# A change to a kernel

A Trainium2 kernel in raw Bass. Each change is traced through the code before it is run; then its result is given, and at the end why.

## The inputs

From the reference program:

~~~python
D_MODEL = 2048
BATCH = 1
SEQ = 256
DEPTH = 1
EPS = 1e-6
SSD_WIDTH = D_MODEL // 2
SSD_HEAD_DIM = 64
SSD_HEADS = SSD_WIDTH // SSD_HEAD_DIM
SSD_GROUPS = 2
SSD_STATE = 128
SSD_CONV = 4
SSD_CHUNK = 128
ATT_WIDTH = D_MODEL - SSD_WIDTH
ATT_HEAD_DIM = 128
ATT_HEADS = ATT_WIDTH // ATT_HEAD_DIM
ATT_KV_HEADS = 4
IDX_HEADS = 16
IDX_HEAD_DIM = 64
IDX_TOPK_MAX = 256
Q_BLOCK = 128
D_FF = 4 * D_MODEL
MIX_WIDTH = SSD_WIDTH + ATT_WIDTH
DT_COL_SCALE = 0.1
N_Z = SSD_WIDTH
N_BC = SSD_GROUPS * SSD_STATE
CONV_CH = SSD_WIDTH + 2 * N_BC
N_DT = SSD_HEADS
N_Q = ATT_HEADS * ATT_HEAD_DIM
N_KV = ATT_KV_HEADS * ATT_HEAD_DIM
N_QI = IDX_HEADS * IDX_HEAD_DIM
N_KI = IDX_HEAD_DIM
N_WI = IDX_HEADS
IN_SIZES = (N_Z, CONV_CH, N_DT, N_Q, N_KV, N_KV, N_QI, N_KI, N_WI)
IN_WIDTH = N_Z + CONV_CH + N_DT + N_Q + 2 * N_KV + N_QI + N_KI + N_WI
N_MIXERS = 4
FOX_HEADS = 16
FOX_HEAD_DIM = D_MODEL // FOX_HEADS
LRU_WIDTH = 2688
LRU_BLOCKS = 16
CONV_WIDTH = 4
LRU_C = 8.0
def setup_inputs(seed=0):
    out = dict(first_inputs(seed))
    for name, value in second_inputs(seed + 1).items():
        if name != "x":
            out[name + "_2"] = value
    return out
def setup_inputs(seed=0):
    import zlib
    import numpy as np
    out = dict(_drawn_inputs(seed))
    spreads = {}
    factors = {'conv_b': 6.945,
     'g_ssd': 12.521,
     'g_q': 8.0,
     'g_k': 8.0,
     'g_kidx': 4.6,
     'g_mlp': 3.274,
     'fox_b_f_2': 24.48,
     'norm_g_2': 8.0}
    for name, (base, spread) in spreads.items():
        noise = np.random.default_rng([zlib.crc32(name.encode()), seed]).standard_normal(out[name].shape)
        drawn = base * np.exp(spread * noise) if base else spread * noise
        out[name] = __import__('jax').numpy.asarray(drawn.astype(out[name].dtype))
    for name, factor in factors.items():
        out[name] = (out[name] * factor).astype(out[name].dtype)
    return out
~~~

## The kernel

This version passes the check below. Parts that the changes do not touch are left out, as marked.

~~~python
from contextlib import ExitStack
import concourse.bass as bass
from concourse import mybir
P = 128
TOK = 256
NT = TOK // P
D = 2048
KT = D // P
EPS = 1e-6
NEG = -1e30
SSD_W, HEADS_S, HD_S, GROUPS, STATE, TAPS = 1024, 16, 64, 2, 128, 4
HPG = HEADS_S // GROUPS
# ... lines 13 to 49 left out
def hybrid_then_fox(nc, x, g_mix, w_in, conv_w, conv_b, dt_bias, a_log, d_skip, g_ssd, g_q, g_k,
# ... lines 51 to 53 left out
    with ctx:
# ... lines 55 to 58 left out
        ident = sb("ident", [P, P])
        junk = sb("junk", [P, 512], BF16)
        ssq = sb("ssq", [P, NT, 4])
        gT = sb("gT", [P, 4 * KT])
        rstd = sb("rstd", [P, 6, NT])
# ... lines 64 to 87 left out
        arena = region(arena, [("XHL", [P, KT, 2, TOK], F32R)])
        slots = [P, 3 * SLOT + 4 * 512 + (TURNS - 1) * ASIDE]
        arena = lined_up(region(arena, [("wh", slots, F32R)]))
        X, XHL, TH, TS, TL, wh = (T[n] for n in "X XHL TH TS TL wh".split())
# ... lines 92 to 94 left out
        at = region(arena, [("SM", [P, NT, W_SMALL], F32), ("VB", [P, 3 * HEADS_S + HD_I], F32),
                            ("PR", [PARAMS + 3 * KT, P], F32), ("PC", [P, PARAMS], F32),
# ... lines 97 to 102 left out
        at3 = region(at2, [("XC", [P, CONV_CH // P, TOK], F32)], [("PTm", [P, HEADS_A, 3 * P], F32)],
                     [("GR", [KT, P], F32)])
        low = region(at, [("NHm", [P, KT, W_SMALL], F32R)])
        region(low, [("NRm", [P, KT, W_SMALL], F32)], [("NLm", [P, KT, W_SMALL], F32R)])
# ... lines 107 to 123 left out
        low = region(at, [("NHf", [P, KT, HEADS_F], F32R)])
        region(low, [("NRf", [P, KT, HEADS_F], F32)], [("NLf", [P, KT, HEADS_F], F32R)])
# ... lines 126 to 132 left out
        SM, VB, PR, PC, SQS, DTS, FMm, Um, Vm, MK = (T[n] for n in "SM VB PR PC SQS DTS FMm Um Vm MK".split())
        CB, BM, Y, XD, E, GS, XC, PTm, XDD, ST = (T[n] for n in "CB BM Y XD E GS XC PTm XDD ST".split())
        GR = T["GR"]
        U, Q, K, Z, QI, R, QT, KTt, KI2, KIT = (T[n] for n in "U Q K Z QI R QT KTt KI2 KIT".split())
        SC, WK, GT, EQ, CS, M8, Lm, V = (T[n] for n in "SC WK GT EQ CS M8 Lm V".split())
        HB, FQ, hh, hl, RB, FK, G1, FV, PTf = (T[n] for n in "HB FQ hh hl RB FK G1 FV PTf".split())
        Lf, FS, FB, CT, BT, Uf, ONE = (T[n] for n in "Lf FS FB CT BT Uf ONE".split())
# ... lines 140 to 145 left out
        bank = [ctx.enter_context(nc.psum_tensor(f"bank{i}", [P, 512], F32)) for i in range(8)]
        acc = [[bank[0], bank[1]], [bank[2], bank[3]]]
# ... lines 148 to 150 left out
        lo_ready = sem("lo_ready")
        chunk_used = sem("chunk_used")
# ... lines 153 to 182 left out
        act_order = sem("act_order")
        sum_ready = sem("sum_ready")
        ssq_ready = sem("ssq_ready")
# ... lines 186 to 189 left out
        piece_landed = [sem(f"piece_landed{k}") for k in range(KT)]
# ... lines 191 to 218 left out
        FOX = [("fq", 0), ("fk", D)]
# ... lines 220 to 231 left out
        B_FOX, O_FOX = B_M1 + 2 * B_HALF, O_M1 + O_HALF + O_DOWN[1] + DOWN
        def fox_acc(n):
            return O_FOX + (2 * n - (1 if n else 0) if n <= 8 else 7 + n)
        B_FOUT, O_FOUT = B_FOX + len(FOX), fox_acc(len(FOX))
        B_M2, O_M2 = B_FOUT + DOWN, O_FOUT + DOWN
# ... lines 237 to 243 left out
        PHASES.update((b, (3, 0)) for b in wide_chunks)
# ... lines 245 to 289 left out
        for n in range(8):
            use(("xt", 0, n))
# ... lines 292 to 294 left out
        for m in (1, 2):
            for n in range(8):
                use(("xt", m, n))
# ... lines 298 to 300 left out
        for n in range(8):
            use(("xt", 3, n))
# ... lines 303 to 320 left out
        def wait_emptied(eng, name):
            b, n = uses[name]
            eng.wait_ge(side_free[b], n + 1)
# ... lines 324 to 338 left out
        def _(sp):
            def chunk(w, b, j, k0, col):
                if not (isinstance(b, int) and b == 0):
                    sp.wait_ge(chunk_used, 4 * b + j - 3)
# ... lines 343 to 347 left out
            def half_panels(w, b, col):
                for j in range(4):
                    sp.wait_ge(chunk_used, 4 * b + j - 3)
# ... lines 351 to 357 left out
            def mlp(w_a, w_b, b0, last_gain=None):
                for half in range(2):
# ... lines 360 to 370 left out
                    if half:
                        for i in range(SLOTS):
                            bi, j = b + UP + i // 4, i % 4
                            sp.wait_ge(chunk_used, 4 * bi + j - 3)
# ... lines 375 to 397 left out
            for k in range(KT):
                sp.dma_start(slot(raw, B_WIN, k // 4)[:, k % 4, :], w_in[0][k * P:(k + 1) * P, C_QI:C_QI + 512])\
                  .then_inc(piece_landed[k], 16)
                if k % 2 == 0 and k < KT - 2:
# ... lines 402 to 418 left out
            for n in range(DOWN):
                panel(fox_w_out[0], B_FOUT + n, 0, 512 * n)
# ... lines 421 to 431 left out
        def split(b, j):
            return 4 * b + j - 3
        @block.gpsimd
        def _(pool):
# ... lines 436 to 442 left out
            pool.memset(ident[:, :], 0.0).then_inc(pool_order, 1)
# ... lines 444 to 448 left out
            pool.affine_select(out=ident[:, :], in_=ident[:, :], compare_op=ALU.not_equal, fill=1.0, base=0,
# ... lines 450 to 459 left out
            for i, v in enumerate((g_mlp[0], norm_g[0, 0], norm_g[0, 2])):
                pool.dma_start(PR[PARAMS + KT * i:PARAMS + KT * (i + 1), :], v.rearrange("(k p) -> k p", p=P))\
# ... lines 462 to 466 left out
            pool.wait_ge(chunk_used, 4 * B_FOX)
# ... lines 468 to 493 left out
        def _(act):
# ... lines 495 to 502 left out
            def std(name_in, n_in, name_out, dst, src):
                act.wait_ge(name_in, n_in)
                act.activation(dst, src, ACT.Sqrt).then_inc(name_out, 1)
            def take_quarter(m, q):
                if m == 1:
                    act.wait_ge(chunk_used, 4 * (B_WOUT + DOWN - 1) + q + 1)
                for n in (2 * q, 2 * q + 1):
                    take_pair(m, n)
            def take_pair(m, n):
                wait_full(act, ("xt", m, n))
                for i in range(2):
                    k = 2 * n + i
                    ins = act.activation(XH[:, k, :], side_bank(("xt", m, n))[:, i * TOK:(i + 1) * TOK], ACT.Copy,
                                         scale=gT[:, m * KT + k:m * KT + k + 1])
                ins.then_inc(xh_ready, 1)
            def root(m, n):
                std(var_ready, n, std_ready, rstd[:, m, :], rstd[:, m, :])
# ... lines 520 to 527 left out
            def square_sums(which, q, src):
                act.wait_ge(ssq_ready, 4 * which + q + 1)
                after(act.activation(junk[:, :], src[0], ACT.Square, accum_out=ssq[:, 0, q:q + 1]))
                act.activation(junk[:, :], src[1], ACT.Square, accum_out=ssq[:, 1, q:q + 1]).then_inc(ssq_ready, 1)
            def squares(which, q):
                if which == 2:
                    act.wait_ge(chunk_used, 4 * (B_FOUT + q) + 4)
                    square_sums(which, q, [acc[(O_FOUT + q) % 2][t][:, :] for t in range(NT)])
# ... lines 536 to 549 left out
            def take(kind, o, n, b):
                if kind in ("xbc", "fq", "fk"):
                    return
                act.wait_ge(chunk_used, 4 * b + 4)
                if kind == "k":
                    act.wait_ge(step["conv_done"], 12)
                elif kind == "z" and n == 0:
                    wait_full(act, ("qkt", 5))
                src = acc[o % 2][1]
                rows_root = rstd[:, 0, 1:2]
                if kind == "qi":
                    dst, rows_root = QI[:, 4 * n + 2:4 * n + 4, :].rearrange("p f t -> p (f t)"), 1.0
                elif kind in ("k", "v"):
                    dst = {"k": K, "v": V}[kind][:, 1, :]
                elif kind in ("q", "z"):
                    dst = {"q": Q, "z": Z}[kind][:, 1, 512 * n:512 * n + 512]
                else:
                    dst, rows_root = FV[:, 1, 512 * n:512 * n + 512], rstd[:, 2, 1:2]
# ... lines 568 to 571 left out
            def mlp(b0, o0, u0, which):
# ... lines 573 to 582 left out
                def whole(u, o, b):
                    act.wait_ge(chunk_used, 4 * b + 4)
                    for k in range(2):
                        act.wait_ge(hl_ready, 2 * u + k + 1)
                        act.activation(RB[:, k, :], acc[o % 2][k][:, :], ACT.Relu).then_inc(acc_freed[o % 2][k], 1)
                def part(u, o, b, j):
                    act.wait_ge(chunk_used, 4 * b + j + 1)
                    for k in range(2):
                        act.wait_ge(hl_ready, 2 * u + k + 1)
                        act.activation(RB[:, k, TOK:], acc[o % 2][k][:, TOK:], ACT.Copy).then_inc(part_ready, 1)
# ... lines 593 to 599 left out
                def hidden(j, half, n, b):
# ... lines 601 to 614 left out
                    elif wide:
# ... lines 616 to 623 left out
                for half in range(2):
# ... lines 625 to 630 left out
                    if half:
# ... lines 632 to 637 left out
                        act.wait_ge(chunk_used, after_slot(b + UP, UNITS[-1]))
                        act.activation(RB[:, 0, :], acc[od % 2][0][:, :], ACT.Copy)\
# ... lines 640 to 662 left out
            def first_squares(q):
# ... lines 664 to 670 left out
                if q == 3:
                    ins.then_inc(ssq_ready, 1)
            act.dma_start(GR[:, :], g_mix[0].rearrange("(k p) -> k p", p=P)).then_inc(gmix_landed, 16)
            wait_full(act, "gmix")
            free(act.activation(gT[:, 0:KT], side_bank("gmix")[:, 0:KT], ACT.Copy), "gmix")
# ... lines 676 to 733 left out
            def mix_side(n):
# ... lines 735 to 743 left out
                if n == 6:
                    wait_full(act, "params")
                    act.activation(gT[:, KT:], side_bank("params")[:, PARAMS:PARAMS + 3 * KT], ACT.Copy)\
# ... lines 747 to 808 left out
            def fox_part(n, j):
                acc_o = fox_acc(n) + j // 2
                act.wait_ge(chunk_used, 4 * (B_FOX + n) + j + 1)
                kind, f = FOX[n][0], 4 * (n // 2) + j - 1
                for k in range(2):
                    dst = FQ if kind == "fq" else FK
                    act.activation(dst[:, f + k, :], acc[acc_o % 2][k][:, TOK:], ACT.Copy)\
# ... lines 816 to 845 left out
            def fox_high(n):
                act.wait_ge(chunk_used, 4 * (B_FOUT - 1) + n // 2 + 1)
# ... lines 848 to 860 left out
            def y_high(n):
                wait_full(act, ("yt", n))
                act.activation(XH[:, 2 * n:2 * n + 2, :],
                               side_bank(("yt", n))[:, :].rearrange("p (k t) -> p k t", k=2), ACT.Copy)\
                    .then_inc(xh_ready, 1)
            def o_high(h):
                wait_full(act, ("O", 0, h))
                act.activation(XH[:, 8 + h, :], side_bank(("O", 0, h))[:, 0:TOK], ACT.Copy)\
                   .then_inc(step["oh_ready"], 1)
            y_high(0)
            y_high(1)
            take(*prev)
            hi(B_WOUT, 1)
            y_high(2)
            y_high(3)
            for h in (6, 7):
                attn_pt(0, h, PTm)
            for n in range(DOWN):
                for j in range(4):
                    if n or j >= 2:
                        hi(B_WOUT + n, j)
                    if n == 0 and j >= 2:
                        for h in range(4 * j - 8, 4 * j - 4):
                            o_high(h)
                    if n and j == 2:
                        squares(0, n - 1)
                    if n == DOWN - 1 and j >= 2:
                        take_quarter(1, j - 2)
            late_norm(1, B_M1)
            mlp(B_M1, O_M1, 0, 1)
            late_norm(2, B_FOX)
            seen = {}
            prev = None
            for n, (kind, col) in enumerate(FOX):
                for j in range(4):
                    ahead(hi, B_FOX, 4 * n + j + 1)
                    if j == 0 and prev:
                        take(*prev)
                    fox_side(4 * n + j)
                prev = (kind, fox_acc(n), seen.get(kind, 0), B_FOX + n)
                seen[kind] = seen.get(kind, 0) + 1
            take(*prev)
            attn_pt(1, 15, PTf)
            for h in (9, 10, 11):
                fox_out(h)
            hi(B_FOUT, 1)
            for n in range(2, 6):
                fox_high(n)
            for n in range(DOWN):
                for j in range(4):
                    if n or j >= 2:
                        hi(B_FOUT + n, j)
                    if n == 0 and j >= 2:
                        for h in (2 * j + 8, 2 * j + 9):
                            fox_out(h)
                        fox_high(j + 4)
# ... lines 917 to 922 stand in the diff
            hi(B_M2, 1)
            take_quarter(3, 1)
            take_quarter(3, 2)
            hi(B_M2, 2)
            take_quarter(3, 3)
            mlp(B_M2, O_M2, U_HALF[1], 4)
            for t in range(NT):
                act.wait_ge(tail_summed, t + 1)
                act.activation(junk[:, :], HB[:, t, 1536:], ACT.Square, accum_out=ssq[:, t, 3:4])\
                   .then_inc(tail_squared, 1)
                act.wait_ge(tail_squared, t + 1)
                act.wait_ge(tail_mean, t + 1)
                act.activation(rstd[:, 5, t:t + 1], rstd[:, 5, t:t + 1], ACT.Sqrt).then_inc(tail_root, 1)
        @block.vector
        def _(dve):
            order = [0]
            def after(ins):
                order[0] += 1
                ins.then_inc(dve_order, 1)
                dve.wait_ge(dve_order, order[0])
            def lo(b, j):
                dve.wait_ge(hi_ready, split(b, j))
                dve.tensor_tensor(slot(wl, b, j), slot(raw, b, j), slot(wh, b, j).bitcast(F32), ALU.subtract)\
                   .then_inc(lo_ready, 1)
            def low_xt(name, n, sem_n):
                dve.wait_ge(xh_ready, sem_n)
                bk = side_bank(name)[:, :]
                dst = slice(2 * n, 2 * n + 2)
                ins = dve.tensor_tensor(XL[:, dst, :], bk.rearrange("p (k t) -> p k t", k=2),
                                        XH[:, dst, :].bitcast(F32), ALU.subtract)
                free(ins, name)
            def mean_square(m, n_ssq):
                dve.wait_ge(ssq_ready, n_ssq)
                after(dve.tensor_reduce(rstd[:, m, :], ssq[:, :, :], AX, ALU.add))
                return dve.tensor_scalar(rstd[:, m, :], rstd[:, m, :], 1.0 / D, EPS, ALU.mult, ALU.add)
            def inverse_square(m, n_ssq):
                after(mean_square(m, n_ssq))
                after(dve.reciprocal(rstd[:, m, :], rstd[:, m, :]))
            def inverse_root(m, n):
                dve.wait_ge(std_ready, n)
                dve.reciprocal(rstd[:, m, :], rstd[:, m, :]).then_inc(step["rs_ready"], 1)
                dve.wait_ge(step["rs_ready"], n)
            def low_pair(m, n):
                dve.wait_ge(xh_ready, (0, 12, 20, 36)[m] + n + 1)
                dve.wait_ge(gains_ready, 1)
                for i in range(2):
                    k = 2 * n + i
                    ins = dve.scalar_tensor_tensor(out=XL[:, k, :],
                                                   in0=side_bank(("xt", m, n))[:, i * TOK:(i + 1) * TOK],
                                                   scalar=gT[:, m * KT + k:m * KT + k + 1],
                                                   in1=XH[:, k, :].bitcast(F32), op0=ALU.mult, op1=ALU.subtract)
                free(ins, ("xt", m, n))
            def low_quarter(m, q):
                for n in (2 * q, 2 * q + 1):
                    low_pair(m, n)
            def late_norm(m, b, o):
                lo(b, 0)
                if m == 1:
                    low_quarter(m, 2)
                add_panel(o, b - 1, 3, X, rstd[:, 1, :] if m == 2 else None)
# ... lines 983 to 985 left out
                low_quarter(m, 3)
# ... lines 987 to 1003 left out
            def add_panel(o, b, q, dst, scale=None, first=False):
                dve.wait_ge(chunk_used, 4 * b + 4)
                cols = slice(512 * q, 512 * q + 512)
                for t in range(NT):
                    src = acc[o % 2][t][:, :]
                    if first:
                        ins = dve.tensor_scalar(dst[:, t, cols], src, scale[:, t:t + 1], None, ALU.mult)
                    elif scale is not None:
# ... lines 1012 to 1016 left out
            def take(kind, o, n, b):
                dve.wait_ge(chunk_used, 4 * b + 4)
                if kind == "z" and n == 0:
                    wait_full(dve, ("qkt", 5))
                src = acc[o % 2][0]
                if kind == "qi":
                    dst = QI[:, 4 * n:4 * n + 2, :].rearrange("p f t -> p (f t)")
                elif kind in ("k", "v"):
                    dst = {"k": K, "v": V}[kind][:, 0, :]
                elif kind in ("q", "z"):
                    dst = {"q": Q, "z": Z}[kind][:, 0, 512 * n:512 * n + 512]
                elif kind == "fv":
                    dst = FV[:, 0, 512 * n:512 * n + 512]
                if kind in ("xbc", "fq", "fk"):
# ... lines 1031 to 1033 left out
                    for k in range(2):
                        f = slice(4 * n + 2 * k, 4 * n + 2 * k + 2)
                        dst = U[:, f, TAPS - 1:] if kind == "xbc" else {"fq": FQ, "fk": FK}[kind][:, f, :]
                        src = acc[o % 2][k][:, :].rearrange("p (f t) -> p f t", f=2)
# ... lines 1038 to 1040 left out
                elif kind == "qi":
                    dve.tensor_copy(dst, src[:, :]).then_inc(acc_freed[o % 2][0], 1)
                else:
                    c = rstd[:, 2 if kind == "fv" else 0, 0:1]
                    dve.tensor_scalar(dst, src[:, 0:dst.shape[1]], c, None, ALU.mult)\
                       .then_inc(acc_freed[o % 2][0], 1)
            def attn_logits(a, h, L, M, st):
# ... lines 1048 to 1053 left out
                bk, s0 = side_bank(("S", a, h)), 4 * (h % 4)
                for t in range(NT):
                    ins = dve.tensor_tensor_reduce(L[:, h % L.shape[1], ctr(t)], bk[:, ctr(t)], M[:, ctr(t)], 1.0,
# ... lines 1057 to 1074 left out
            def mlp(b0, o0, u0, dst, m):
                scale = rstd[:, m, :]
                def square(u, o, wide):
                    for k in range(2):
# ... lines 1079 to 1081 left out
                        else:
                            dve.wait_ge(hl_ready, 2 * u + k + 1)
                            dve.wait_ge(part_ready, 2 * (u - u // U_HALF[1] - (1 if u % U_HALF[1] else 0)) + k + 1)
                            dve.tensor_tensor(RB[:, k, 0:TOK], acc[o % 2][k][:, 0:TOK], RB[:, k, TOK:], ALU.add)\
# ... lines 1086 to 1139 left out
                def pair_slot(b, s):
# ... lines 1141 to 1148 left out
                    dve.wait_ge(chunk_used, after_slot(b, UNITS[i - 1]) if i else 4 * b)
# ... lines 1150 to 1164 left out
                def products(b, o):
                    r0, r1 = RB[:, 0, :], RB[:, 1, :]
                    q6, q7, p5 = acc[o % 2][1], acc[(o + 1) % 2][0], acc[(o + 1) % 2][1]
                    c = 6 * (m // 3)
                    dve.wait_ge(chunk_used, after_slot(b, UNITS[-1]))
# ... lines 1170 to 1183 left out
                def direct(b):
                    c = 6 * (m // 3)
                    dve.wait_ge(chunk_used, 4 * (b + 4))
# ... lines 1187 to 1196 left out
                for half in range(2):
# ... lines 1198 to 1212 left out
                    for n in range(2 * half, DOWN):
                        for j in range(8):
# ... lines 1215 to 1220 left out
                            elif n > 0 and j == 1:
# ... lines 1222 to 1225 left out
                            if half == 1 and j in ((5, 7) if n == 2 else (5,)):
                                q = (n - 2) * 2 + j // 2 - 2
                                if m == 1:
                                    low_quarter(2, q)
# ... lines 1230 to 1247 left out
            def narrow_rows(m):
                wait_full(dve, ("narrow_rows", m))
                w = FTT.shape[0] if m else SMT.shape[0]
                for t in range(NT):
                    dst = FS[:, 0, t * w:(t + 1) * w] if m else SM[:, t, :]
                    ins = dve.tensor_scalar(dst, side_bank(("narrow_rows", m))[:, t * w:(t + 1) * w],
                                            rstd[:, m, t:t + 1], None, ALU.mult)
                free(ins, ("narrow_rows", m))
                wait_emptied(dve, ("narrow_rows", m))
            def index_keys():
# ... lines 1258 to 1264 left out
                for t in range(NT):
                    w_i = SM[:, t, HD_I:W_KW]
                    after(dve.tensor_scalar(w_i, w_i, rstd[:, 0, t:t + 1], HEADS_I ** -0.5 * HD_I ** -0.5,
# ... lines 1268 to 1504 left out
            def fox_part(n, j):
# ... lines 1506 to 1508 left out
                for k in range(2):
                    dve.wait_ge(step["fqk_part"], 4 * n - 4 + j - 1 + k + 1)
                    dve.tensor_tensor(dst[:, f + k, :], acc[acc_o % 2][k][:, 0:TOK], dst[:, f + k, :], ALU.add)\
# ... lines 1512 to 1542 left out
            for n in range(8):
                for i in range(2):
                    k = 2 * n + i
                    dve.wait_ge(xh_ready, n + 1)
                    ins = dve.scalar_tensor_tensor(out=XL[:, k, :],
                                                   in0=side_bank(("xt", 0, n))[:, i * TOK:(i + 1) * TOK],
                                                   scalar=gT[:, k:k + 1], in1=XH[:, k, :].bitcast(F32),
                                                   op0=ALU.mult, op1=ALU.subtract)
                    if i == 0:
                        ins.then_inc(opening_low, 1)
                    else:
                        free(ins, ("xt", 0, n))
                    if k:
                        piece(k)
            seen = {}
            prev = None
            for n, (kind, col) in enumerate(WIN):
                for j in range(4):
                    ahead(lo, B_WIN, 4 * n + j + 1)
                    if prev and j == (1 if prev[0] == "z" else 0):
                        take(*prev)
                    mix_side(4 * n + j)
                prev = (kind, O_WIN + n, seen.get(kind, 0), B_WIN + n)
                seen[kind] = seen.get(kind, 0) + 1
            dve.wait_ge(step["y_std"], 1)
            after(dve.reciprocal(SQS[:, 60:64], SQS[:, 60:64]))
            dve.wait_ge(gs_landed, 16)
            gated_norm(0)
            gated_norm(1)
            for h in (6, 7):
                attn_probs(0, h, Lm, SQS[:, 64:80])
            low_xt(("yt", 0), 0, 9)
            low_xt(("yt", 1), 1, 10)
            take(*prev)
            lo(B_WOUT, 1)
            low_xt(("yt", 2), 2, 11)
            low_xt(("yt", 3), 3, 12)
            for n in range(DOWN):
                for j in range(4):
                    if n or j >= 2:
                        lo(B_WOUT + n, j)
                    if n == 0 and j >= 2:
                        for h in range(4 * j - 8, 4 * j - 4):
                            attn_low(h)
                    if n and j == 1:
                        add_panel(O_WOUT + n - 1, B_WOUT + n - 1, n - 1, X)
                        summed(O_WOUT + n - 1)
                    if n == DOWN - 1 and j >= 2:
                        low_quarter(1, j - 2)
            late_norm(1, B_M1, O_WOUT + 3)
            for k in range(2):
                dve.memset(RB[:, k, :], 0.0).then_inc(hl_ready, 1)
            mlp(B_M1, O_M1, 0, X, 1)
            late_norm(2, B_FOX, O_FOX - 1)
            seen = {}
            prev = None
            for n, (kind, col) in enumerate(FOX):
                for j in range(4):
                    ahead(lo, B_FOX, 4 * n + j + 1)
                    if n == 1 and j == 0:
                        columns_factor()
                    fox_side(4 * n + j)
                    if j == 0 and prev and not 2 <= n <= 8:
                        take(*prev)
                prev = (kind, fox_acc(n), seen.get(kind, 0), B_FOX + n)
# ... lines 1608 to 1614 stand in the diff
                    dve.tensor_tensor(HB[:, t, cols], acc[o % 2][t][:, :], G1[:, cols], ALU.mult)\
                       .then_inc(acc_freed[o % 2][t], 1)
            def fox_added(q):
                cols, o = slice(512 * q, 512 * q + 512), O_FOUT + q
                for t in range(NT):
                    dve.wait_ge(acc_freed[o % 2][t], o // 2 + 1)
                for t in range(NT):
                    ins = dve.scalar_tensor_tensor(out=X[:, t, cols], in0=HB[:, t, cols],
                                                   scalar=rstd[:, 4, t:t + 1], in1=X[:, t, cols],
                                                   op0=ALU.mult, op1=ALU.add)
                ins.then_inc(sum_ready, 1)
            def last_gain(q):
                dve.wait_ge(ssq_ready, 18 + q)
                dve.wait_ge(g_landed, 16)
                cols = slice(512 * q, 512 * q + 512)
                for t in range(NT):
                    ins = dve.tensor_tensor(HB[:, t, cols], HB[:, t, cols], G[:, cols], ALU.mult)
                ins.then_inc(step["hb_gained"], 1)
            attn_probs(1, 15, Lf, FST)
            take(*prev)
            lo(B_FOUT, 1)
            for n in range(2, 6):
                fox_low(n)
            for n in range(DOWN):
                for j in range(4):
                    if n or j >= 2:
                        lo(B_FOUT + n, j)
                    if n == 0 and j >= 2:
                        fox_low(j + 4)
# ... lines 1644 to 1655 stand in the diff
            fox_added(3)
            low_quarter(3, 2)
            lo(B_M2, 2)
            low_quarter(3, 3)
            mlp(B_M2, O_M2, U_HALF[1], HB, 3)
            o = O_M2 + O_HALF + O_DOWN[1] + DOWN - 1
            tail = slice(1536, 2048)
            for t in range(NT):
                if t == 0:
                    dve.wait_ge(first_tokens, 1)
                else:
                    dve.wait_ge(chunk_used, 4 * B_END)
                dve.scalar_tensor_tensor(out=HB[:, t, tail], in0=acc[o % 2][t][:, :], scalar=rstd[:, 3, t:t + 1],
                                         in1=HB[:, t, tail], op0=ALU.mult, op1=ALU.add).then_inc(tail_summed, 1)
                mine = rstd[:, 5, t:t + 1]
                dve.wait_ge(ssq_ready, 20)
                dve.wait_ge(tail_squared, t + 1)
                after(dve.tensor_reduce(mine, ssq[:, t, :], AX, ALU.add))
                dve.tensor_scalar(mine, mine, 1.0 / D, EPS, ALU.mult, ALU.add).then_inc(tail_mean, 1)
                dve.wait_ge(tail_summed, t + 1)
                dve.tensor_tensor(HB[:, t, tail], HB[:, t, tail], G[:, tail], ALU.mult)\
                   .then_inc(step["hb_gained"], 1)
                dve.wait_ge(tail_root, t + 1)
                dve.reciprocal(mine, mine).then_inc(tail_inverse, 1)
                dve.wait_ge(tail_inverse, t + 1)
                dve.wait_ge(x_back, 64)
                dve.wait_ge(step["hb_gained"], 4 + t)
                for q in range(4):
                    cols = slice(512 * q, 512 * q + 512)
                    dve.scalar_tensor_tensor(out=X[:, t, cols], in0=HB[:, t, cols], scalar=mine,
                                             in1=X[:, t, cols], op0=ALU.mult, op1=ALU.add).then_inc(x_final, 1)
        @block.tensor
        def _(pe):
            def acc_wait(o, n=None):
                n = o // 2 if n is None else n
                if not (isinstance(n, int) and n == 0):
                    for t in range(2):
                        pe.wait_ge(acc_freed[o % 2][t], n)
            def rows(b, j, o_par, first, last, k0, h=XH, l=XL, tokens=range(NT), used=chunk_used):
                pe.wait_ge(lo_ready, split(b, j))
                for kk in range(4):
                    for t in tokens:
                        o = acc[o_par][t][:, :]
                        sh, sl = (z[:, k0 + kk, t * P:(t + 1) * P] for z in (h, l))
                        mh, ml = (slot(z, b, j)[:, kk, :] for z in (wh, wl))
                        pe.matmul(o, sh, mh, start=first and kk == 0, stop=False)
                        pe.matmul(o, sh, ml, start=False, stop=False)
                        mm = pe.matmul(o, sl, mh, start=False, stop=last and kk == 3)
                if used is not None:
                    mm.then_inc(used, 1)
            def cols(b, j, o_par, first, last, k0):
                pe.wait_ge(lo_ready, split(b, j))
                for kk in range(4):
                    mm = k_tile(b, j, kk, o_par, first and kk == 0, last and kk == 3, k0 + kk)
                mm.then_inc(chunk_used, 1)
            def half_cols(b, o):
                for j in range(4):
                    x, e = o + j // 2, j % 2
                    if e == 0:
                        acc_wait(x)
                    pe.wait_ge(lo_ready, split(b, j))
                    for kk in range(8):
                        k = 8 * e + kk
                        at = 256 * (kk % 2)
                        for f in range(2):
                            bk = acc[x % 2][f]
                            sh, sl = (slot(z, b, j)[:, kk // 2, at + f * P:at + (f + 1) * P] for z in (wh, wl))
                            pe.matmul(bk[:, :].rearrange("p (s t) -> p s t", s=2), sh, XHL[:, k, :, :],
                                      start=k == 0, stop=False, skip_group_check=True)
                            mm = pe.matmul(bk[:, 0:TOK], sl, XH[:, k, :], start=False, stop=k == KT - 1,
                                           skip_group_check=True)
                    mm.then_inc(chunk_used, 1)
                    yield j
            def k_tile(b, j, kk, o_par, first, last, k):
                for f in range(4):
                    o = acc[o_par][f // 2][:, TOK * (f % 2):TOK * (f % 2 + 1)]
                    sh, sl = (slot(z, b, j)[:, kk, f * P:(f + 1) * P] for z in (wh, wl))
                    mh, ml = XH[:, k, :], XL[:, k, :]
                    pe.matmul(o, sh, mh, start=first and f % 2 == 0, stop=False, skip_group_check=True)
# ... lines 1735 to 1743 stand in the diff
            def opening_panel():
                warm(6)
                fill("gmix")
                warm(6)
                turn_first(0)
                warm(6)
                for k in range(KT):
                    if k % 2:
                        wait_emptied(pe, ("xt", 0, k // 2))
                    else:
                        pe.wait_ge(opening_low, k // 2 + 1)
                    pe.wait_ge(piece_low, k + 1)
                    mm = k_tile(B_WIN, k // 4, k % 4, O_WIN % 2, k == 0, k == KT - 1, k)
                    if k % 4 == 3:
                        mm.then_inc(chunk_used, 1)
                    if k == 0 or k % 2 and k < KT - 3:
                        turn_first(k // 2 + (2 if k else 1))
            def turn_quarter(m, q):
                pe.wait_ge(sum_ready, 4 * (m - 1) + q + 1)
                for n in (2 * q, 2 * q + 1):
                    turn_pair(m, n)
            def turn_pair(m, n):
                wait_free(pe, ("xt", m, n))
                bk = side_bank(("xt", m, n))
                for i in range(4):
                    k, t = 2 * n + i // 2, i % 2
# ... lines 1770 to 1790 stand in the diff
                    if form is cols:
                        cols(b, j, o % 2, j == 0, j == 3, 4 * j)
                    else:
                        rows(b, j, o % 2, j == 0, j == 3, 4 * j)
                    side_work(plan, slot + j)
            def three(bk, a, w, first=False, last=False):
                pe.matmul(bk[:, :], a[0], w[0], start=first, stop=False)
                pe.matmul(bk[:, :], a[0], w[1], start=False, stop=False)
                return pe.matmul(bk[:, :], a[1], w[0], start=False, stop=last)
            def eight(b, s):
                j = s % 4
                pe.wait_ge(lo_ready, split(b + s // 4, j))
                for k in range(2):
                    for t in range(NT):
                        a = [z[:, 2 * s + k, t * P:(t + 1) * P] for z in (hh, hl)]
                        for c in range(2):
                            mm = three(side[2 * t + c], a, [slot(z, b + s // 4, j)[:, 2 * k + c, :] for z in (wh, wl)],
                                       s == 0 and k == 0, s == SLOTS - 1 and k == 1)
                mm.then_inc(chunk_used, 1)
            def seven(m, b, s, o):
                j, i = s % 4, UNITS.index(s)
                cs, ch, cl = combos(m, i)
                n, first, last = unit(m, i), i == 0, i == NU - 1
                w11, w_right, w21, w22 = ([slot(z, b + s // 4, j)[:, q, :] for z in (wh, wl)] for q in range(4))
                t1, t2, t4 = ([z[:, q, :] for z in (TH, TL)] for q in range(3))
                s1, s2, s3, s4 = ([z[:, q, :] for z in (ch, cl)] for q in range(4))
                a11, a12 = ([z[:, 2 * s + k, 0:P] for z in (hh, hl)] for k in range(2))
                a22 = [z[:, 2 * s + 1, P:2 * P] for z in (hh, hl)]
                p1, q6, q7, p5 = acc[o % 2][0], acc[o % 2][1], acc[(o + 1) % 2][0], acc[(o + 1) % 2][1]
                pe.wait_ge(lo_ready, split(b + s // 4, j))
                three(p1, a11, w11, first, last)
                three(side[0], a12, w21)
                pe.wait_ge(comb_low, n + 1)
                three(side[1], s4, w22)
                three(q7, s3, w_right, first, last)
                pe.wait_ge(mixed_low, n + 1)
                three(p5, s1, t1, first, last)
                three(q6, s2, t2, first, last)
                three(side[2], a22, t4).then_inc(chunk_used, 1)
            def mlp(m, b0, o0, u0):
# ... lines 1831 to 1837 stand in the diff
                                pass
                    if half:
                        for s in range(SLOTS):
                            pe.wait_ge(hl_ready, 2 * (u + s) + 2)
                            if s == UNITS[0]:
                                acc_wait(o + O_DOWN[1])
                                acc_wait(o + O_DOWN[1] + 1)
                            if s in UNITS:
                                seven(m, b + UP, s, o + O_DOWN[1])
                            else:
                                eight(b + UP, s)
                    for n in range(2 * half, DOWN):
                        on = o + O_DOWN[half] + n
                        acc_wait(on)
                        for j in range(8):
                            if n == 0:
                                pe.wait_ge(hl_ready, 2 * (u + up_acc(half, j + 1)) + 2)
                            if m == 3 and half == 1 and n == DOWN - 1 and j > 5:
                                continue
                            rows(b + UP + 2 * n + j // 4, j % 4, on % 2, j == 0, j == 7, 4 * j, hh, hl)
                            if half == 1 and m == 1 and j in ((3, 5) if n == 2 else (3,)):
                                turn_quarter(2, (n - 2) * 2 + j // 2 - 1)
                if m == 3:
                    rows(B_END - 1, 2, on % 2, False, False, 24, hh, hl, [0], None)
                    rows(B_END - 1, 3, on % 2, False, True, 28, hh, hl, [0], first_tokens)
                    rows(B_END - 1, 2, on % 2, False, False, 24, hh, hl, [1])
                    rows(B_END - 1, 3, on % 2, False, True, 28, hh, hl, [1])
            def attn_scores(a, h):
                bk = side_bank(("S", a, h))
                q, k = (FQ[:, h, :], FK[:, h, :]) if a else (QT[:, h, :], KTt[:, h // (HEADS_A // KV_A), :])
                for t in range(NT):
                    mm = pe.matmul(bk[:, ctr(t)], q[:, t * P:(t + 1) * P], k[:, 0:(t + 1) * P],
                                   start=True, stop=True)
                return mm
            def attn_turn(a, h, L):
                pe.wait_ge(step["probs_ready"], a * HEADS_A + h + 1)
                bk = side_bank(("PT", a, h))
                for i in range(3):
                    mm = pe.transpose(bk[:, i * P:(i + 1) * P], L[:, h % L.shape[1], i * P:(i + 1) * P], ident[:, :])
                return mm
            def attn_values(a, h, PT):
                wait_emptied(pe, ("PT", a, h))
                o = fox_acc(8 + h // 4) if a else (O_WIN + 10)
                if not a or h % 4 == 0:
                    for t in range(NT):
                        pe.wait_ge(acc_freed[o % 2][t], o // 2 + 1)
                bk = side_bank(("O", a, h))
                vs = FV if a else V
                kv = h if a else h // (HEADS_A // KV_A)
                c = slice(kv * HD, (kv + 1) * HD)
                pe.matmul(bk[:, 0:TOK], vs[:, 0, c], PT[:, h, 0:TOK], start=True, stop=False)
                return pe.matmul(bk[:, P:TOK], vs[:, 1, c], PT[:, h, TOK:3 * P], start=False, stop=True)
            def index_scores(g):
                t, per, hs = score_heads(g)
                for i in range(per):
                    h, width = hs[i], P * (t + 1)
                    p0 = HD_I * (h % 2)
# ... lines 1895 to 1898 left out
            def turn4(name, blocks):
                for i, blk in enumerate(blocks):
                    mm = pe.transpose(side_bank(name)[:, i * P:(i + 1) * P], blk, ident[:, :])
                return mm
            def fill(name):
                wait_free(pe, name)
                bk = side_bank(name)
                kind = name if isinstance(name, str) else name[0]
                if kind == "gmix":
                    pe.wait_ge(gmix_landed, 16)
                    mm = pe.transpose(bk[:, 0:KT], GR[:, :], ident[0:KT, 0:KT])
                elif kind == "narrow":
# ... lines 1911 to 1913 left out
                    o = bk[0:h.shape[2], 0:TOK]
                    for k in range(KT):
                        pe.matmul(o, h[:, k, :], XH[:, k, :], start=k == 0, stop=False)
                        pe.matmul(o, h[:, k, :], XL[:, k, :], start=False, stop=False)
                        mm = pe.matmul(o, l[:, k, :], XH[:, k, :], start=False, stop=k == KT - 1)
                elif kind == "narrow_rows":
# ... lines 1920 to 1923 left out
                    for t in range(NT):
                        mm = pe.transpose(bk[:, t * w:(t + 1) * w], src[:, t * P:(t + 1) * P], ident[0:w, 0:w])
                elif kind == "rbc":
                    pe.wait_ge(step["rs_ready"], 1 if name[1] == 0 else 2)
                    for t in range(NT):
                        mm = pe.matmul(bk[:, t * P:(t + 1) * P], rstd[:, name[1], t:t + 1].broadcast_to([P, P]),
                                       ident[:, :], start=True, stop=True)
                elif kind == "params":
                    pe.wait_ge(vec_landed, 16 * 11)
                    n = PARAMS + 3 * KT
                    mm = pe.transpose(bk[:, 0:n], PR[:, :], ident[0:n, 0:n])
                elif kind == "ki":
                    pe.wait_ge(step["ki_rows"], 4)
                    mm = turn4(name, [KI2[:, t, :] for t in range(NT)])
                elif kind == "score":
# ... lines 1939 to 1941 left out
                elif kind == "cum":
# ... lines 1943 to 1946 left out
                    pe.matmul(bk[:, 0:16], Um[:, :], adt, start=True, stop=True)
                    mm = pe.matmul(bk[:, 16:32], Vm[:, :], adt, start=True, stop=True)
                elif kind == "seg":
                    c, n = name[1:]
                    pe.wait_ge(step["decay_in"], c + 1)
                    mm = pe.matmul(bk[:, :], Vm[:, :], E[:, 4 * n:4 * n + 4, :].rearrange("p h l -> p (h l)"),
                                   start=True, stop=True)
                elif kind == "xst":
# ... lines 1955 to 1958 left out
                elif kind == "cb":
                    for c in range(NT):
                        for g in range(GROUPS):
                            tk = slice(c * P, (c + 1) * P)
                            mm = pe.matmul(bk[:, (2 * c + g) * P:(2 * c + g + 1) * P],
                                           XC[:, 8 + g, tk], XC[:, 10 + g, tk], start=True, stop=True)
                elif kind == "state":
# ... lines 1966 to 1968 left out
                    mm = pe.matmul(bk[:, :], BM[:, 0, g * STATE:(g + 1) * STATE], XDD[:, 512 * g:512 * g + 512],
                                   start=True, stop=True)
                elif kind == "diag":
# ... lines 1972 to 1974 left out
                    for i in range(HPG):
                        h = HPG * g + i
                        mm = pe.matmul(bk[:, i * HD_S:(i + 1) * HD_S], E[:, h, :],
                                       XD[:, c, h * HD_S:(h + 1) * HD_S], start=True, stop=True)
                elif kind == "off":
                    g = name[1]
                    wait_emptied(pe, ("state", g))
                    mm = pe.matmul(bk[:, :], XC[:, 10 + g, P:2 * P], ST[:, g, :], start=True, stop=True)
                elif kind == "qkt":
# ... lines 1984 to 1987 left out
                elif kind == "yt":
# ... lines 1989 to 1991 left out
                elif kind == "S":
# ... lines 1993 to 1998 left out
                    elif h == 0:
# ... lines 2000 to 2002 left out
                elif kind == "PT":
                    mm = attn_turn(name[1], name[2], Lf if name[1] else Lm)
                elif kind == "O":
                    mm = attn_values(name[1], name[2], PTf if name[1] else PTm)
                else:
# ... lines 2008 to 2010 left out
                    pe.matmul(bk[0:HEADS_F, 0:P], first, Uf[:, :], start=True, stop=True)
                    pe.matmul(bk[0:HEADS_F, P:TOK], first, ONE[:, :], start=True, stop=False)
                    mm = pe.matmul(bk[0:HEADS_F, P:TOK], second, Uf[:, :], start=False, stop=True)
# ... lines 2014 to 2023 left out
            acc_wait(O_WOUT)
            for j in range(4):
                if j == 1:
                    side_work(MIX_AT, 45)
                elif j > 1:
# ... lines 2029 to 2033 left out
            for n in range(1, DOWN):
                acc_wait(O_WOUT + n)
                for j in range(4):
                    rows(B_WOUT + n, j, (O_WOUT + n) % 2, j == 0, j == 3, 4 * j)
                    if n == DOWN - 1 and j < 3:
                        turn_quarter(1, j)
            mlp(1, B_M1, O_M1, 0)
            first_panel(cols, 2, B_FOX, O_FOX, FOX_AT)
            for n, (kind, col) in enumerate(FOX):
# ... lines 2043 to 2045 left out
                elif n:
                    panel(rows, B_FOX + n, fox_acc(n), FOX_AT, 4 * n)
            acc_wait(O_FOUT)
            for j in range(4):
                pe.wait_ge(step["fl_ready"], 2 * j + 2)
                rows(B_FOUT, j, O_FOUT % 2, j == 0, j == 3, 4 * j)
                if j < 2:
                    side_work(FOX_AT, 48 + j)
            for n in range(1, DOWN):
                panel(rows, B_FOUT + n, O_FOUT + n)
# ... lines 2056 to 2073 left out
~~~

## The check

Each version is built for the chip and then run in the instruction-level simulator with its race detector on. The run must end, and the outputs must be finite and agree with the reference within bounds. A version can fail by a data race, a semaphore race, a deadlock, NaN or inf, wrong values, a read of memory that it has not written, or a refusal by the build. The simulator fills memory that was never written with NaN and refuses most reads of bytes that still belong to an earlier tile. The race detector takes semaphore waits and drains, with what follows from them, as order. Queue order serves between TensorE's matmuls and transposes, except in the row-tile case below; on another engine it does not order a compute instruction's write after an earlier compute instruction's read, whatever the distance. It also counts as data races, when nothing orders them, two engines on one PSUM bank and 32-partition quadrant, reads included; two matmuls from different row tiles of one tiling mode into one bank and quadrant; and two Pool instructions in which different Q7 cores both read or both write the same 16 partitions, the cores being counted from each operand's start partition. A wait on an engine's compute instruction covers its earlier compute instructions. Most reads of SBUF or PSUM bytes last written under another tensor's name are refused, padding included.

## Change 1, to the kernel above

~~~diff
--- before.py
+++ after.py
@@ -917,6 +917,7 @@
                     if n and j == 1:
                         squares(2, n - 1)
             hi(B_M2, 0)
+            act.activation(rstd[:, 5, :], rstd[:, 2, :], ACT.Sqrt)
             squares(2, 3)
             root(4, 3)
             take_quarter(3, 0)
@@ -1608,7 +1609,10 @@
                 seen[kind] = seen.get(kind, 0) + 1
             def fox_panel(q):
                 cols, o = slice(512 * q, 512 * q + 512), O_FOUT + q
-                dve.wait_ge(ssq_ready, 10 + q)
+                if q < 3:
+                    dve.wait_ge(ssq_ready, 10 + q)
+                else:
+                    dve.wait_ge(chunk_used, 4 * (B_FOUT + q) + 4)
                 if q == 0:
                     dve.wait_ge(g1_landed, 16)
                 for t in range(NT):
@@ -1644,12 +1648,12 @@
                     if n and j == 1:
                         fox_panel(n - 1)
             lo(B_M2, 0)
+            fox_panel(3)
             mean_square(4, 13).then_inc(var_ready, 1)
-            fox_panel(3)
             inverse_root(4, 3)
             fox_added(0)
+            low_quarter(3, 0)
             fox_added(1)
-            low_quarter(3, 0)
             lo(B_M2, 1)
             low_quarter(3, 1)
             fox_added(2)
@@ -1735,9 +1739,9 @@
                     pe.matmul(o, sh, ml, start=False, stop=False, skip_group_check=True)
                     mm = pe.matmul(o, sl, mh, start=False, stop=last, skip_group_check=True)
                 return mm
-            def warm(n):
+            def warm(n, bk=acc[1][1]):
                 for i in range(n):
-                    pe.transpose(acc[1][1][:, 0:P], ident[:, :], ident[:, :])
+                    pe.transpose(bk[:, 0:P], ident[:, :], ident[:, :])
             def turn_first(n):
                 pe.wait_ge(x_landed[n], 16)
                 turn_pair(0, n)
@@ -1770,21 +1774,29 @@
                     mm = pe.transpose(bk[:, i * P:(i + 1) * P], X[:, t, k * P:(k + 1) * P], ident[:, :])
                 full(mm, ("xt", m, n))
             def first_panel(form, m, b, o, plan={}):
-                late = m in (1, 2)
-                if not late:
-                    turn_quarter(m, 0)
-                    turn_quarter(m, 1)
                 for j in range(4):
                     if j == 0:
                         acc_wait(o)
                     wait_emptied(pe, ("xt", m, 2 * j))
                     wait_emptied(pe, ("xt", m, 2 * j + 1))
                     form(b, j, o % 2, j == 0, j == 3, 4 * j)
-                    if late and j == 1:
+                    if j == 1:
                         turn_quarter(m, 3)
-                    if not late and j < 2:
-                        turn_quarter(m, j + 2)
                     side_work(plan, j)
+            def normed_panel(m, b, o):
+                acc_wait(o)
+                warm(30, acc[o % 2][1])
+                turn_quarter(m, 0)
+                for k in range(KT):
+                    if k % 2 == 0:
+                        wait_emptied(pe, ("xt", m, k // 2))
+                    if k % 4 == 0:
+                        pe.wait_ge(lo_ready, split(b, k // 4))
+                    mm = k_tile(b, k // 4, k % 4, o % 2, k == 0, k == KT - 1, k)
+                    if k % 4 == 3:
+                        mm.then_inc(chunk_used, 1)
+                    if k % 4 == 1 and k < 12:
+                        turn_quarter(m, k // 4 + 1)
             def panel(form, b, o, plan={}, slot=0):
                 acc_wait(o)
                 for j in range(4):
@@ -1831,7 +1843,9 @@
                 for half in range(2):
                     b, o, u = b0 + half * B_HALF, o0 + half * O_HALF, u0 + half * U_HALF[0]
                     for n in range(UP):
-                        if half == 0 and n == 0:
+                        if half == 0 and n == 0 and m == 3:
+                            normed_panel(m, b, o)
+                        elif half == 0 and n == 0:
                             first_panel(cols, m, b, o)
                         else:
                             for j in half_cols(b + n, o + up_acc(half, n)):
~~~

### Trace

1. Hunks in diff order.
 - ACT: a new Sqrt from `rstd[:, 2, :]` to `rstd[:, 5, :]`, between `hi(B_M2, 0)` and `squares(2, 3)`; no semaphore.
 - DVE `fox_panel`: for q = 3 the wait on `ssq_ready` 13 becomes a wait on `chunk_used`; the banks are `acc[(O_FOUT + 3) % 2]`.
 - DVE order: `fox_panel(3)` now precedes `mean_square(4, 13)`; `low_quarter(3, 0)` now precedes `fox_added(1)`.
 - PE `warm`: gains a bank argument, with the old bank as default.
 - PE `first_panel`: loses its branch for m outside (1, 2); new `normed_panel` with warm transposes, turns and k tiles.
 - PE `mlp`: m == 3 calls `normed_panel`.

2. The new Sqrt. Its output `rstd[:, 5, :]` is [128, 2] FP32 in SBUF, legal for ScalarE. The next printed writer of plane 5 is the DVE tail, `after(dve.tensor_reduce(mine, ...))`, behind `dve.wait_ge(tail_squared, t + 1)`. That semaphore is raised by a later ACT compute instruction, and a wait on a compute instruction covers its engine's earlier compute instructions, so the two writes are ordered. Its input, plane 2, was already used by ACT as `rstd[:, 2, 1:2]` in `take` for "fv"; `inverse_root(2, ...)` writes it long before. The result is overwritten before it is used. Nothing fails on the printed lines.

3. `ssq_ready` values. `first_squares` at q == 3 gives 1. `square_sums(which, q)` waits for 4*which + q + 1 and adds one. For which = 2: q = 0 waits 9 and leaves 10; q = 1 leaves 11; q = 2 leaves 12; q = 3 waits 12 and leaves 13. The old wait `10 + q` therefore meant that ACT had finished the squares of the same panel q: 10, 11, 12, 13. For q = 0 to 2 this still stands.

4. What does ACT read in `squares(2, 3)`? `act.wait_ge(chunk_used, 4 * (B_FOUT + q) + 4)`, then `square_sums(which, q, [acc[(O_FOUT + q) % 2][t][:, :] for t in range(NT)])`. The sources are the two PSUM banks of the accumulator pair with parity (O_FOUT + 3) % 2, all 128 partitions, first t = 0, then t = 1. The last one raises `ssq_ready` to 13.

5. What does DVE read in `fox_panel(3)`? `dve.tensor_tensor(HB[:, t, cols], acc[o % 2][t][:, :], G1[:, cols], ALU.mult)` with `o = O_FOUT + 3`: the same two banks, the same partitions. Its wait is now `chunk_used >= 4 * (B_FOUT + 3) + 4`, exactly the value that ACT waits for. Both engines are released by the same PE matmul.

6. Is there another order between them? DVE's preceding instruction is `lo(B_M2, 0)`, which waits `hi_ready` at split(B_M2, 0). That is raised by ACT's `hi(B_M2, 0)`, which stands before the Sqrt and before `squares(2, 3)` in ACT's queue, so it covers neither square. The previous `fox_panel(2)` waited for `ssq_ready` 12, which covers `squares(2, 2)` only. `mean_square(4, 13)` does wait for 13, but it now stands after `fox_panel(3)`. In the other direction, `squares(2, 3)` waits on `ssq_ready` 12, raised by ACT itself, and on `chunk_used`, raised by PE; `fox_panel(3)` raises only `acc_freed`, which ACT does not wait on here. The `g1_landed` wait belongs to q == 0. So nothing orders the two engines' reads.

7. Does a pair of reads matter? The Trainium skill's PSUM page says that ScalarE and VectorE on one bank and quadrant at once raise `PSUM_COLLISION`, reads against reads included, with wrong data for colliding readers. The check counts it as a data race too. ACT reads bank t = 0 first and so does DVE, so they overlap in practice as well: ACT has a Sqrt ahead of it, and DVE a subtraction.

8. A second effect of the same wait: `fox_panel(3)` raises `acc_freed` of that pair, and before this change that implied ACT had finished reading. Now PE's `acc_wait` for O_M2 + 1 may pass on DVE alone. PE first does `normed_panel`, whose `turn_quarter(3, 0)` needs `fox_added(0)`, which follows `inverse_root(4, 3)` and hence `ssq_ready` 13. That dependence closes this effect.

9. Can the new PE order hang? `turn_quarter(3, 0)` waits `sum_ready` 4*2 + 0 + 1 = 9, from `fox_added(0)`. At k = 0 `wait_emptied` of ("xt", 3, 0) needs `low_quarter(3, 0)`, now next on DVE, fed by ACT's `take_quarter(3, 0)`. At k = 1 PE turns quarter 1, needing 10 from `fox_added(1)`, which needs no PE step. At k = 4 `lo(B_M2, 1)` and `low_quarter(3, 1)` serve; at k = 5 quarter 2 needs 11 from `fox_added(2)`. At k = 8, `low_quarter(3, 2)` and `lo(B_M2, 2)` come before `low_quarter(3, 3)`; at k = 9 quarter 3 needs 12 from `fox_added(3)`, already issued. At k = 12, chunk 3's split comes from `mlp`, whose lines are left out. No cycle appears.

10. Warm transposes: `acc_wait(o)` precedes `warm(30, acc[o % 2][1])`, and o = O_M2 = O_FOUT + 4 has the parity of O_FOUT + 2, whose DVE panel waited for `ssq_ready` 12. ACT and DVE have left that bank. At k = 0, f = 0 and 2 start each bank afresh, so the transposed identity is overwritten.

11. Weighing: the hang question, the Sqrt and the warm bank close. The open fault is ACT's `squares(2, 3)` against DVE's `fox_panel(3)` on the same two PSUM banks, unordered on every schedule. The values would probably still agree in simulation, but the race detector is forecast to report the bank conflict first.

Verdict before the run: it fails with a data race (chance of passing: 4 in 100).

### Result

The version failed with a data race.

~~~text
PsumBankConflict: PSUM bank conflict (core 0): Activation READ(bank0) and the earlier DVE READ(bank0) both use PSUM bank 0, partitions 0-31, and nothing orders them: the earlier instruction is DVE instruction #1095 and engine Activation is only synchronized with DVE instructions through #1093.
Prior Instruction I-5385 : DVE TensorTensor wait:S[chunk_used]>=252 out=[dt.float32@HB_108_set+1536:[[4096, 128], [1, 512]]] in=[dt.float32@bank0_set:[[512, 128], [1, 512]], dt.float32@G1_116_set+1536:[[2048, 128], [1, 512]]] op=AluOpType.mult  update:S[acc_freed00]++1
Current Instruction I-2577 : ACT Activation wait:S[ssq_ready]>=12 out=[dt.bfloat16@junk_set:[[512, 128], [1, 512]], dt.float32@ssq_set+3:[[8, 128], [1, 1]]] in=[dt.float32@bank0_set:[[512, 128], [1, 512]], 0, 1, 0] func=ActivationFunctionType.Square  update:S[act_order]++1
~~~

## Trying a fix

Steps 4 to 6 of the trace found this fault. DVE's TensorTensor behind `chunk_used` 252 is `fox_panel(3)`; ACT's Square behind `ssq_ready` 12 is `squares(2, 3)`. Both read bank 0, and ACT knows DVE only through #1093, not #1095. Restoring `ssq_ready` 13 orders them.

~~~diff
--- before.py
+++ after.py
@@ -1610,8 +1610,5 @@
             def fox_panel(q):
                 cols, o = slice(512 * q, 512 * q + 512), O_FOUT + q
-                if q < 3:
-                    dve.wait_ge(ssq_ready, 10 + q)
-                else:
-                    dve.wait_ge(chunk_used, 4 * (B_FOUT + q) + 4)
+                dve.wait_ge(ssq_ready, 10 + q)
                 if q == 0:
                     dve.wait_ge(g1_landed, 16)
~~~

`ssq_ready` reaches 13 only when ACT's second square of panel 3 ends, so both banks are free of ACT before DVE reads. ACT's squares wait on nothing that `fox_panel(3)` raises, so no cycle arises. The moved `fox_panel(3)`, the early Sqrt, the warm transposes and `normed_panel` stay. The remaining risk is a hidden fault in those parts, chiefly around chunk 3 and the left-out `mlp` lines; the printed waits show none. Chance of passing: 90 in 100.

The patched version passed the check.

The patched version passed, which confirms that the restored wait removes the conflict without a deadlock or wrong values in the check; it was not run on a chip. The patch cures the fault: ACT's second square of panel 3 now completes before DVE reads either bank. It gives up the change's early release on `chunk_used`, but `fox_panel(3)` still precedes `mean_square(4, 13)`. No other printed place needs the mend.

## Why change 1 failed

The deciding rule, in the check's text and on the Trainium skill's PSUM page, is that two engines on one bank and 32-partition quadrant conflict, reads included. Before the change, the `ssq_ready` wait in `fox_panel` kept DVE behind ACT's squares for all four panels.

A chip is exposed: the skill reports ScalarE and VectorE reads overlapping on one bank raising `PSUM_COLLISION`, with mostly wrong data for the readers. Actual overlap of this pair on a chip: not run.

The trace in hindsight. The trace's forecast was right. Steps 5 and 6 decided it.

Step 9 is false in "`fox_added(1)`, which needs no PE step": on DVE it now follows `low_quarter(3, 0)`, whose `xh_ready` wait depends on PE's turn of quarter 0. PE has issued that turn by k = 1, so there is still no cycle.

Step 9's chunk 3 and the writer of plane 2 in step 2 rest on left-out lines. Step 7's "so they overlap in practice as well" does not follow from the order in which each engine takes the banks; it is a guess, as are step 11's agreeing values. The patched version leaves the Sqrt, the warm transposes and `normed_panel` untouched, and its pass settles those doubts for the check.

To carry over. When a wait on another reader's completion is replaced by a wait on the producer, check whether that reader is on another engine and reads the same PSUM bank and quadrant: there, two reads need an order too.
